# A change to a kernel

A Trainium2 kernel in raw Bass for eight cores. Each change is traced through the code before it is run; then its result is given, and at the end why.

## The inputs

From the reference program:

~~~python
D_MODEL = 1024
BATCH = 8
SEQ = 2048
DEPTH = 1
EPS = 1e-6
PLE_DIM = 256
S5_GROUP_CH = 16
S5_GROUPS = D_MODEL // 32
S5_WIDTH = S5_GROUPS * S5_GROUP_CH
S5_STATE = 64
LRU_HEAD_DIM = 64
LRU_WIDTH = D_MODEL
LRU_HEADS = LRU_WIDTH // LRU_HEAD_DIM
LRU_C = 8.0
CONV_WIDTH = 4
FFN_HIDDEN = -(-8 * D_MODEL // (3 * 256)) * 256
IN_COLS = S5_WIDTH + LRU_WIDTH + 2 * D_MODEL
def setup_inputs(seed: int = 0) -> dict:
    key = jax.random.key(seed)
    ks = jax.random.split(key, 40)
    f32 = jnp.float32
    def nrm(k, shape, scale):
        return jax.random.normal(k, shape, f32) * scale
    def gain(k, shape):
        return 1.0 + 0.01 * jax.random.normal(k, shape, f32)
    G, N, P = S5_GROUPS, S5_STATE, S5_GROUP_CH
    lam_re = -0.5 + 0.01 * jax.random.normal(ks[3], (DEPTH, G, N), f32)
    lam_im = jnp.pi * jnp.arange(N, dtype=f32)[None, None, :] + 0.01 * jax.random.normal(ks[4], (DEPTH, G, N), f32)
    log_dt = jax.random.uniform(ks[5], (DEPTH, G), f32, math.log(1e-3), math.log(1e-1))
    u_a = jax.random.uniform(ks[16], (DEPTH, LRU_WIDTH), f32, 0.9, 0.999)
    a_base = u_a ** (1.0 / LRU_C)
    lru_lambda = jnp.log(a_base) - jnp.log1p(-a_base)
    return {
        "x": nrm(ks[0], (BATCH, SEQ, D_MODEL), 1.0),
        "p": nrm(ks[1], (DEPTH, BATCH, SEQ, PLE_DIM), 1.0),
        "g_mix": gain(ks[2], (DEPTH, D_MODEL)),
        "w_in": nrm(ks[6], (DEPTH, D_MODEL, IN_COLS), D_MODEL ** -0.5),
        "b_in": nrm(ks[7], (DEPTH, IN_COLS), 0.01),
        "lam_re": lam_re,
        "lam_im": lam_im,
        "log_dt": log_dt,
        "s5_b_re": nrm(ks[8], (DEPTH, G, N, P), (2 * P) ** -0.5),
        "s5_b_im": nrm(ks[9], (DEPTH, G, N, P), (2 * P) ** -0.5),
        "s5_c_re": nrm(ks[10], (DEPTH, G, P, N), N ** -0.5),
        "s5_c_im": nrm(ks[11], (DEPTH, G, P, N), N ** -0.5),
        "s5_d": nrm(ks[12], (DEPTH, G, P), 1.0),
        "w_glu": nrm(ks[13], (DEPTH, S5_WIDTH, S5_WIDTH), S5_WIDTH ** -0.5),
        "b_glu": nrm(ks[14], (DEPTH, S5_WIDTH), 0.01),
        "conv_w": nrm(ks[15], (DEPTH, CONV_WIDTH, LRU_WIDTH), CONV_WIDTH ** -0.5),
        "conv_b": nrm(ks[17], (DEPTH, LRU_WIDTH), 0.01),
        "w_r": nrm(ks[18], (DEPTH, LRU_HEADS, LRU_HEAD_DIM, LRU_HEAD_DIM), LRU_HEAD_DIM ** -0.5),
        "b_r": nrm(ks[19], (DEPTH, LRU_HEADS, LRU_HEAD_DIM), 0.01),
        "w_i": nrm(ks[20], (DEPTH, LRU_HEADS, LRU_HEAD_DIM, LRU_HEAD_DIM), LRU_HEAD_DIM ** -0.5),
        "b_i": nrm(ks[21], (DEPTH, LRU_HEADS, LRU_HEAD_DIM), 0.01),
        "lru_lambda": lru_lambda,
        "w_a_out": nrm(ks[22], (DEPTH, S5_WIDTH, D_MODEL), S5_WIDTH ** -0.5),
        "w_b_out": nrm(ks[23], (DEPTH, LRU_WIDTH, D_MODEL), LRU_WIDTH ** -0.5),
        "w_o": nrm(ks[24], (DEPTH, D_MODEL, D_MODEL), D_MODEL ** -0.5),
        "g_ffn": gain(ks[25], (DEPTH, D_MODEL)),
        "w_ffn_gate": nrm(ks[26], (DEPTH, D_MODEL, FFN_HIDDEN), D_MODEL ** -0.5),
        "w_ffn_up": nrm(ks[27], (DEPTH, D_MODEL, FFN_HIDDEN), D_MODEL ** -0.5),
        "w_ffn_down": nrm(ks[28], (DEPTH, FFN_HIDDEN, D_MODEL), FFN_HIDDEN ** -0.5),
        "g_ple_gate": gain(ks[29], (DEPTH, D_MODEL)),
        "w_ple_gate": nrm(ks[30], (DEPTH, D_MODEL, D_MODEL), D_MODEL ** -0.5),
        "b_ple_gate": nrm(ks[31], (DEPTH, D_MODEL), 0.01),
        "w_ple": nrm(ks[32], (DEPTH, PLE_DIM, D_MODEL), PLE_DIM ** -0.5),
        "g_ple": gain(ks[33], (DEPTH, D_MODEL)),
        "g_final": gain(ks[34], (D_MODEL,)),
    }
~~~

## The kernel

This version passes the check below. Parts that the changes do not touch are left out, as marked.

~~~python
import math
from contextlib import ExitStack
import numpy as np
import concourse.bass as bass
import concourse.mybir as mybir
from concourse.bass_utils import run_bass_kernel_spmd
F32 = mybir.dt.float32
BF16 = mybir.dt.bfloat16
I32 = mybir.dt.int32
AF = mybir.ActivationFunctionType
ALU = mybir.AluOpType
D = 1024
L = 2048
TB = 512
NB = L // TB
PLE = 256
S5W = 512
FFN = 2816
T8 = 8
NCH = TB // T8
NSLOT = 9
SLOT = 2048
NTAB = 81
EPS = 1e-6
TWO_PI = float(2 * math.pi)
PI = 3.1415925
SQRT2 = float(math.sqrt(2.0))
C_BIN, C_BGLU, C_CONVW, C_CONVB, C_BR, C_BI, C_LAM, NCOL = 0, 28, 32, 64, 72, 80, 88, 96
G_MIX, G_FFN, G_PLEG, G_PLE, G_FIN = range(5)
E_UA, E_UB, E_GA, E_PA, E_GB, E_PB, E_WO, E_FF, E_DN, E_PL, E_PG, NENT = 0, 2, 6, 10, 12, 16, 20, 24, 46, 58, 59, 63
def order():
    out = []
    def add(kind, b, i=0, j=0):
        out.append((kind, b, i, j))
    add("init", 0)
    for kind, i in (("xl", 0), ("xl", 1), ("xq", 0), ("xs", 0), ("xl", 2), ("xq", 1), ("xs", 1), ("xl", 3), ("xt", 0), ("xq", 2), ("xs", 2), ("xt", 1), ("xq", 3), ("xs", 3),
                    ("xt", 2), ("xt", 3), ("ub", 0), ("ub", 1), ("k1", 0), ("lc", 0), ("ri", 0), ("lc", 1), ("ri", 1), ("ub", 2), ("k2", 0), ("lt", 0), ("lt", 1), ("ub", 3), ("lg", 0),
                    ("lc", 2), ("ri", 2), ("lc", 3), ("ri", 3), ("le", 0), ("k3", 0), ("ub", 4), ("lt", 2), ("lt", 3), ("ub", 5), ("lg", 1), ("k4", 0), ("lc", 4), ("ri", 4), ("lc", 5), ("ri", 5),
                    ("le", 1), ("ua", 0), ("ua", 1), ("bi", 0), ("ua", 2), ("ua", 3), ("bi", 1), ("lt", 4), ("lt", 5), ("ub", 6), ("ub", 7), ("k5", 0), ("lg", 2),
                    ("lc", 6), ("ri", 6), ("lc", 7), ("ri", 7), ("le", 2), ("sxm", 0), ("sxa", 0), ("sxb", 0), ("lt", 6), ("lt", 7), ("lg", 3),
                    ("sxc", 0), ("sxd", 0), ("sxm", 1), ("le", 3), ("sym", 0), ("sya", 0), ("sya", 1), ("syb", 0), ("syb", 1), ("bo", 0),
# ... lines 42 to 48 left out
    for b in range(NB):
        n = b + 1
        at = {}
        def plan(blk, table):
            for slot, kinds in table:
                at.setdefault(slot, []).extend((kind, blk, i, 0) for kind, i in kinds)
        if n < NB and b == 0:
            plan(n, (("M0", (("xq", 0), ("xq", 1), ("xs", 0), ("xl", 2), ("xs", 1), ("xl", 3))), ("M1", (("xt", 0), ("xt", 1), ("xq", 2), ("xs", 2))), ("M2", (("xq", 3), ("xs", 3), ("xt", 2))),
                     ("M3", (("xt", 3), ("ua", 0), ("ua", 1), ("bi", 0))), ("M4", (("ua", 2), ("ua", 3), ("bi", 1))), ("M5", (("ub", 0), ("ub", 1), ("lc", 0))),
                     ("M6", (("lc", 1),)), ("M7", (("ub", 2), ("ub", 3), ("ri", 0))), ("W0", (("ri", 1), ("lg", 0))), ("W1", (("lt", 0), ("lt", 1))), ("W3", (("le", 0),)),
                     ("F3", (("sxm", 0), ("lc", 2))), ("F4", (("sxa", 0), ("lc", 3))), ("F5", (("ri", 2), ("ub", 4))), ("F6", (("ri", 3), ("lt", 2), ("lt", 3), ("sxb", 0))),
                     ("F7", (("lg", 1), ("ub", 5), ("lc", 4), ("sxc", 0))), ("F8", (("lc", 5), ("sxd", 0))), ("F9", (("sym", 0), ("le", 1), ("sya", 0))),
                     ("F10", (("sya", 1), ("syb", 0), ("syb", 1), ("ri", 4), ("ub", 6))), ("F11", (("ri", 5), ("lt", 4), ("lt", 5), ("bo", 0), ("ub", 7))),
                     ("F12", (("lg", 2), ("lc", 6))), ("F13", (("lc", 7), ("sxm", 1))), ("F14", (("le", 2), ("sxa", 1))), ("F15", (("ri", 6), ("sxb", 1))), ("F16", (("ri", 7), ("lt", 6), ("lt", 7))),
                     ("F17", (("lg", 3), ("sxc", 1))), ("F18", (("sxd", 1), ("sym", 1))), ("F19", (("le", 3),)), ("F20", (("sya", 2),)), ("F21", (("sya", 3), ("syb", 2), ("syb", 3))),
                     ("D0", (("bo", 1),))))
        elif n < NB:
            plan(n, (("M1", (("sxm", 0),)), ("M2", (("sxa", 0), ("ub", 0))), ("M3", (("sxb", 0), ("ub", 1))), ("M4", (("sxc", 0), ("lc", 0))), ("M5", (("sxd", 0), ("lc", 1))),
                     ("M6", (("sym", 0), ("sya", 0), ("sya", 1), ("syb", 0), ("syb", 1))), ("M7", (("ub", 2), ("ub", 3), ("ri", 0), ("bo", 0))),
                     ("W0", (("ri", 1), ("lg", 0))), ("W1", (("lt", 0), ("lt", 1))), ("W3", (("le", 0),)),
                     ("F3", (("lc", 2),)), ("F4", (("lc", 3),)), ("F5", (("ri", 2), ("ub", 4))), ("F6", (("ri", 3), ("lt", 2), ("lt", 3))),
                     ("F7", (("lg", 1), ("ub", 5), ("lc", 4))), ("F8", (("lc", 5),)), ("F9", (("le", 1), ("ub", 6))),
                     ("F10", (("ri", 4),)), ("F11", (("ri", 5), ("lt", 4), ("lt", 5), ("ub", 7), ("sxm", 1))), ("F12", (("lg", 2), ("lc", 6), ("sxa", 1))), ("F13", (("lc", 7),)), ("F14", (("le", 2),)),
                     ("F15", (("ri", 6), ("sxb", 1))), ("F16", (("ri", 7), ("lt", 6), ("lt", 7))), ("F17", (("lg", 3), ("sxc", 1))), ("F18", (("sxd", 1), ("sym", 1))),
                     ("F19", (("le", 3),)), ("F20", (("sya", 2),)), ("F21", (("sya", 3), ("syb", 2), ("syb", 3))), ("D0", (("bo", 1),))))
        if n < NB:
            plan(n, (("D4", (("glm", 0),)), ("D5", (("gle", 0), ("glm", 1), ("gle", 1))), ("D6", (("gle", 2), ("gle", 3)))))
        if b + 2 < NB:
            plan(b + 2, (("D0", (("xl", 0), ("xl", 1))), ("D4", (("xq", 0),)), ("D5", (("xq", 1), ("xs", 0), ("xl", 2))), ("D6", (("xs", 1), ("xl", 3), ("xt", 0))), ("D7", (("xt", 1),)),
                         ("D8", (("xq", 2),)), ("D9", (("xs", 2), ("xq", 3))), ("D10", (("xs", 3), ("ga", 0), ("xt", 2))), ("D11", (("xt", 3),)),
                         ("P1", (("ua", 0), ("ua", 1), ("bi", 0))), ("P2", (("ua", 2), ("ua", 3), ("bi", 1)))))
        def beside(slot):
            out.extend(at.get(slot, []))
# ... lines 82 to 117 left out
        for c in range(3, 22):
# ... lines 119 to 122 left out
        for h in range(2):
# ... lines 124 to 128 left out
            for tt in range(4):
# ... lines 130 to 133 left out
                elif tt == 0:
                    add("nq", b, 1, 0)
                    beside("D10")
                elif tt == 1:
                    add("nq", b, 1, 1)
                    add("pe", b, 0)
                    add("pq", b, 0)
                    add("ns", b, 1, 0)
                    beside("D11")
                elif tt == 2:
                    add("nq", b, 1, 2)
                    add("ns", b, 1, 1)
                    beside("D12")
                else:
                    add("nq", b, 1, 3)
        for kind, i in (("pa", 0), ("nt", 0), ("nt", 1), ("ns", 2), ("pg", 0), ("ns", 3), ("nt", 2), ("pe", 1), ("pq", 1), ("px", 0), ("pg", 1), ("gm", 0), ("pa", 1), ("fq", 0), ("nt", 3),
                        ("pf", 0), ("pe", 2), ("pq", 2), ("px", 1), ("pg", 2), ("pa", 2), ("fq", 1), ("pf", 1), ("pe", 3), ("pq", 3), ("px", 2), ("pg", 3), ("pa", 3), ("fq", 2), ("pf", 2), ("px", 3)):
# ... lines 151 to 179 left out
SCAN_RING = ("xT", "ua", "ub", "r", "i")
def bank_table(steps):
    at, had, user = {}, [0] * 8, [None] * 8
# ... lines 183 to 185 left out
        kind = g[0]
        if kind in SCAN_RING:
# ... lines 188 to 191 left out
        if kind in ("y", "gl"):
# ... lines 193 to 195 left out
        if kind in ("wo", "pg"):
# ... lines 197 to 201 left out
        if kind in ("fg", "fu"):
            return 2 + (2 * g[2]) % 6 + (kind == "fu"), 1
        if kind in ("G", "Tp"):
            return 4 + g[1] % 4, 1
        if kind in ("gb", "pb") and g[2] == 0:
# ... lines 207 to 222 left out
def slab_table(steps):
    slabs, where, last = [], {}, []
    dn_used = 0
    def add(key, entry, n, end):
        where[key] = len(slabs)
        slabs.append((entry, n))
        last.append(end)
    for kind, b, i, j in steps:
        if kind in ("ua", "ub") and i % 2 == 0:
# ... lines 232 to 254 left out
        elif kind == "pe" and i == 0:
            add(("pT", b), -1 - b, 1024, ("e", b, 3))
            add(("pl", b), E_PL, 2048, ("e", b, 3))
            for q in range(4):
                add(("pg", b, q), E_PG + q, 2048, ("pg", b, 3))
    return slabs, where, last
ROOTS = ("xq", "nq", "pq", "fq")
def build_nc():
    nc = bass.Bass("TRN2", target_bir_lowering=False)
    def din(name, shape):
        return nc.dram_tensor(name, list(shape), F32, kind="ExternalInput").ap()
# ... lines 266 to 274 left out
    gains_d = din("gains", [5, D])
# ... lines 276 to 280 left out
    out_d = nc.dram_tensor("out", [L, D], F32, kind="ExternalOutput").ap()
    du_d = nc.dram_tensor("u_rows", [2, 256, 512], BF16).ap()
    dz_d = nc.dram_tensor("z_rows", [2, 256, 512], BF16).ap()
    steps = order()
    at = bank_table(steps)
# ... lines 286 to 290 left out
    for n, (kind, b, h, j) in enumerate(steps):
# ... lines 292 to 302 left out
    with ExitStack() as es:
        def sb(name, shape, dt):
            return es.enter_context(nc.sbuf_tensor(name, list(shape), dt))
# ... lines 306 to 320 left out
        gA = sb("gA", [128, D], F32)
        gB = sb("gB", [128, D], F32)
        gC = sb("gC", [128, D], F32)
# ... lines 324 to 336 left out
        xnf = sb("xnf", [128, 2 * D], BF16)
# ... lines 338 to 342 left out
        stat = sb("stat", [128, 20], F32)
        rcol = sb("rcol", [128, 20], F32)
        cst = sb("cst", [128, 3], F32)
        ps = es.enter_context(nc.psum_tensor("ps", [128, 8, 512], F32))
        def sem(name):
            return es.enter_context(nc.semaphore("s_" + name))
# ... lines 349 to 351 left out
        dn_pe = sem("dn_pe")
        dcol_d, dset, dident, dgate, dglu = sem("dcol_d"), sem("dset"), sem("dident"), sem("dgate"), sem("dglu")
        dgA, dgB, dgC = sem("dgA"), sem("dgB"), sem("dgC")
# ... lines 355 to 365 left out
        nq_a, ns_v, mrg_v = sem("nq_a"), sem("ns_v"), sem("mrg_v")
        pq_a, pg_a, px_v, fq_a, pf_v = sem("pq_a"), sem("pg_a"), sem("px_v"), sem("fq_a"), sem("pf_v")
# ... lines 368 to 373 left out
        hid_f = hid[:].bitcast(F32)
        E = hid[:, 0:7680]
        Cre, Cim = hid_f[:, 3840:4096], hid_f[:, 4096:4352]
        CB = hid[:, 8704:9728]
# ... lines 378 to 384 left out
        SET_A = 12
        SET_V = {"init": 15, "lam": 17, "logm": 18, "theta": 23, "theta8": 28, "ang": 30, "angle": 34, "mag": 36, "cos": 39,
                 "pow": 42, "cprime": 65, "E": 71}
        SET_P = 16
        def S(i):
            return stmp[:, i * 512:(i + 1) * 512]
        def F(i, n=1):
            return ftmp[:, i * 512:(i + n) * 512]
        def g(i):
            return near_f[:, 1024 + 16 * i:1024 + 16 * i + 16]
        def blk(buf, k):
            return buf[:, k * TB:(k + 1) * TB]
        def xr_tile(tt):
            return x_res[:, tt * D:(tt + 1) * D]
        def lru_buf(b, m, q):
            lent = hm[(b + 1) % 2][:].bitcast(F32)
            if m % 2 == 0:
                return lent[:, q * 512:(q + 1) * 512]
            return lent[:, 1536:2048] if q == 0 else F(1 + q)
        def gate_tmp(q):
            return hid_f[:, 2048 + q * 512:2560 + q * 512]
        def col(c):
            return colp[:, c:c + 1]
        def hc(c):
            return hcol[:, c:c + 1]
        def pair3(ap, h):
            return ap[:, h * 512:(h + 1) * 512].rearrange("q (i c) -> q i c", c=NCH)
        def v3(ap):
            return ap.rearrange("q (i c) -> q i c", c=NCH)
        def u_groups(f):
            return U[:, (f // 2) * 1024:(f // 2 + 1) * 1024].rearrange("q (i g c) -> q i g c", g=2, c=NCH)[:, :, f % 2, :]
        def sbf(part, h):
            return s_bf[:, part * 1056 + h * 528:part * 1056 + (h + 1) * 528].rearrange("q (i c) -> q i c", c=66)
        def fill_of(group):
            _, _, last, k, _ = at[group]
            return filled[last], k + 1
        def drain_of(group):
            _, _, last, k, _ = at[group]
            return drained[last], k + 1
        def drained_by(group):
            return drained[at[group][2]]
        def bank_of(group):
            first, n = at[group][:2]
            return ps[:, first, :] if n == 1 else ps[:, first:first + 2, :].rearrange("q n c -> q (n c)")
        def n_group(b, w, tt):
            return ("wo", b, tt) if w == 0 else ("dn", b, 1, tt)
        def root_of(kind, b, i=0, j=0):
            return root_p, 2 * roots[(kind, b, i, j)] + 2
        def dgA_for_mix(b):
            return 16 if b < 3 else 48
        def dgA_for_gate(b):
            return 32 if b == 0 else 64
        @block.sync
        def sp(e):
            for kind, b, i, j in steps:
                t0 = b * TB
                if kind == "init":
                    e.dma_start(out=colp[:], in_=colp_d).then_inc(dcol_d, 16)
                    e.dma_start(out=gA[:], in_=gains_d[G_MIX:G_MIX + 1, :].broadcast_to([128, D])).then_inc(dgA, 16)
                elif kind == "k1":
                    for o, a in ((near_f[:, 1024:1072], s5p_d), (iota, iota_d), (Craw, s5c_d), (Braw, s5b_d), (dtab[:], s5d_d)):
                        e.dma_start(out=o, in_=a).then_inc(dset, 16)
                    e.dma_start(out=gB[:], in_=gains_d[G_FFN:G_FFN + 1, :].broadcast_to([128, D])).then_inc(dgB, 16)
                    e.dma_start(out=gC[:], in_=gains_d[G_FIN:G_FIN + 1, :].broadcast_to([128, D])).then_inc(dgC, 16)
                elif kind == "xl":
# ... lines 450 to 455 left out
                elif kind == "bi":
                    e.wait_ge(*drain_of(("ua", b, 2 * i + 1)))
                    if b > 0:
                        e.wait_ge(du_r[i], 128 * b)
# ... lines 460 to 476 left out
                elif kind == "xr":
                    if b == 0:
                        e.wait_ge(set_v, SET_V["E"])
                    for tt in range(4):
                        if b > 0:
                            e.wait_ge(dout[tt], 16 * b)
                        e.dma_start(out=xr_tile(tt), in_=x_d[t0 + tt * 128:t0 + (tt + 1) * 128, :]).then_inc(dxr[tt], 16)
                elif kind == "ga":
                    e.wait_ge(xs_v, 4 * (b + 1))
                    e.dma_start(out=gA[:], in_=gains_d[G_PLEG:G_PLEG + 1, :].broadcast_to([128, D])).then_inc(dgA, 16)
                elif kind == "ffm" and i == 3:
                    e.wait_ge(ns_v, 8 * b + 4)
                    e.dma_start(out=gB[:], in_=gains_d[G_PLE:G_PLE + 1, :].broadcast_to([128, D])).then_inc(dgB, 16)
                elif kind == "gm" and b + 3 < NB:
                    e.wait_ge(ns_v, 8 * b + 8)
                    e.dma_start(out=gA[:], in_=gains_d[G_MIX:G_MIX + 1, :].broadcast_to([128, D])).then_inc(dgA, 16)
                elif kind == "pf":
                    e.wait_ge(pf_v, 4 * b + i + 1)
                    e.dma_start(out=out_d[t0 + i * 128:t0 + (i + 1) * 128, :], in_=xr_tile(i)).then_inc(dout[i], 16)
                    if i == 2 and b + 1 < NB:
                        e.wait_ge(*drain_of(("e", b, 3)))
                        e.dma_start(out=gB[:], in_=gains_d[G_FFN:G_FFN + 1, :].broadcast_to([128, D])).then_inc(dgB, 16)
            for tt in range(4):
                e.wait_ge(dout[tt], 16 * NB)
        @block.gpsimd
        def pool(e):
            def issue(n):
                if n >= NSLOT:
                    end = slab_end[n - NSLOT]
                    if isinstance(end, int):
                        e.wait_ge(dn_pe, end)
                    else:
                        e.wait_ge(*fill_of(end))
                entry, size = slabs[n]
                src = wall_d[entry] if entry >= 0 else p_d[-1 - entry]
                e.dma_start(out=slots[n % NSLOT][:, 0:size], in_=src[:, 0:size]).then_inc(dslab[n % NSLOT], 16)
            done = 0
            def chain():
                nonlocal done
                if done:
                    e.wait_ge(set_p, done)
                done += 1
            def root(ready, c):
                e.wait_ge(*ready)
                e.tensor_scalar(out=rcol[:, c:c + 1], in0=stat[:, c:c + 1], scalar1=1.0 / D, scalar2=EPS, op0=ALU.mult, op1=ALU.add).then_inc(root_p, 1)
                e.wait_ge(root_p, 2 * roots[steps[n]] + 1)
                e.tensor_tensor(out=rcol[:, c:c + 1], in0=rcol[:, c:c + 1], in1=half_col, op=ALU.pow).then_inc(root_p, 1)
# ... lines 524 to 537 left out
                        def rows(a):
                            return a[:, 128 * h:128 * h + 128].rearrange("q (i p) -> q i p", p=16).unsqueeze(2).broadcast_to([128, 8, 8, 16])
                        def power(a):
                            return a[:, 128 * h:128 * h + 128].rearrange("q (i d) -> q i d", d=16)[:, :, 0:8].unsqueeze(3).broadcast_to([128, 8, 8, 16])
                        def v4(a):
                            return a.rearrange("q (i t p) -> q i t p", t=8, p=16)
# ... lines 544 to 588 left out
            def slab(key):
                n = slab_of[key]
                e.wait_ge(dslab[n % NSLOT], 16 * (n // NSLOT + 1))
                return slots[n % NSLOT]
            def bank_for(group):
                for bank, k in at[group][4]:
                    e.wait_ge(drained[bank], k)
                return bank_of(group)
            def full(group):
                return filled[at[group][2]]
            def dense(group, w, c0, step, kt, rhs):
                bank = bank_for(group)
                for k in range(kt):
                    mm = e.matmul(bank, lhsT=w[:, c0 + k * step:c0 + k * step + 128], rhs=rhs(k), start=(k == 0), stop=(k == kt - 1))
                mm.then_inc(full(group), 1)
            def turned(group, src):
                bank = bank_for(group).bitcast(BF16)
                for k in range(8):
                    mm = e.transpose(out=bank[:, k * 128:(k + 1) * 128], in_=src[:, k * 128:(k + 1) * 128], identity=ident_bf[:])
                mm.then_inc(full(group), 1)
# ... lines 609 to 760 left out
        def act(e):
            def evict(group, out, in_, func, **kw):
                e.wait_ge(*fill_of(group))
                e.activation(out=out, in_=in_, func=func, **kw).then_inc(drained_by(group), 1)
            for kind, b, i, j in steps:
# ... lines 766 to 851 left out
                elif kind == "mg":
                    if i >= 2:
                        e.wait_ge(mrg_v, 8 * b + i - 1)
                    elif b == 0 and i == 0:
                        e.wait_ge(set_p, SET_P)
                    evict(("ga", b, i), gate_tmp(2 * (i % 2)), bank_of(("ga", b, i)), AF.Tanh, bias=hc(C_BIN + 12 + i), scale=0.5)
                    evict(("gb", b, i), gate_tmp(2 * (i % 2) + 1), bank_of(("gb", b, i)), AF.Tanh, bias=hc(C_BIN + 20 + i), scale=0.5)
                elif kind == "nq":
                    w = 4 + 4 * i + j
                    if j >= 2:
                        e.wait_ge(*fill_of(("nT", b, i, j - 2)))
                    elif i == 1:
                        e.wait_ge(*fill_of(("nT", b, 0, j + 2)))
                    elif b > 0:
                        e.wait_ge(*fill_of(("nT", b - 1, 1, j + 2)))
                    e.wait_ge(*drain_of(n_group(b, i, j)))
                    e.activation(out=xnf[:, (j % 2) * D:(j % 2 + 1) * D], in_=xr_tile(j), func=AF.Square, accum_out=stat[:, w:w + 1]).then_inc(nq_a, 1)
                elif kind == "nt":
                    evict(("nT", b, i, j), h2[:].rearrange("q (k t) -> q k t", t=TB)[:, :, j * 128:(j + 1) * 128],
                          bank_of(("nT", b, i, j)).bitcast(BF16).rearrange("q (k t) -> q k t", t=128), AF.Copy)
                elif kind == "ffe":
                    if i >= 2:
                        e.wait_ge(*drain_of(("fu", b, i - 2)))
                    elif b > 0:
                        e.wait_ge(px_v, 4 * b)
                    evict(("fg", b, i), F(i % 2), bank_of(("fg", b, i)), AF.Silu)
                elif kind == "pq":
                    k = 4 * b + i
                    if i == 0:
                        e.wait_ge(glu_v, 4 * min(b + 2, NB))
                    if k > 0:
                        e.wait_ge(pq_a, k)
                    e.wait_ge(*fill_of(("e", b, i)))
                    e.activation(out=F(2).bitcast(BF16), in_=bank_of(("e", b, i)), func=AF.Square, accum_out=stat[:, 12 + i:13 + i]).then_inc(pq_a, 1)
                elif kind == "pg":
                    e.wait_ge(*fill_of(("pg", b, i)))
                    e.activation(out=bank_of(("pg", b, i)), in_=bank_of(("pg", b, i)), func=AF.Tanh, scale=0.5).then_inc(pg_a, 1)
                elif kind == "fq":
                    k = 4 * b + i
                    if k > 0:
                        e.wait_ge(fq_a, k)
                    e.wait_ge(px_v, k + 1)
                    e.activation(out=F(3).bitcast(BF16), in_=xr_tile(i), func=AF.Square, accum_out=stat[:, 16 + i:17 + i]).then_inc(fq_a, 1)
        @block.vector
        def dve(e):
            done = 0
            def chain():
                nonlocal done
                if done:
                    e.wait_ge(set_v, done)
                done += 1
            def zero(ap, value=0.0):
                nonlocal done
                e.memset(ap, value).then_inc(set_v, 1)
                done += 1
            def tt_(out, a, c, op=ALU.mult):
                chain()
                e.tensor_tensor(out=out, in0=a, in1=c, op=op).then_inc(set_v, 1)
            def ts_(out, a, s1, s2=None, op0=ALU.mult, op1=None):
                chain()
                if op1 is None:
                    e.tensor_scalar(out=out, in0=a, scalar1=s1, scalar2=None, op0=op0).then_inc(set_v, 1)
                else:
                    e.tensor_scalar(out=out, in0=a, scalar1=s1, scalar2=s2, op0=op0, op1=op1).then_inc(set_v, 1)
            def reduce_angle(dst, src, whole, part):
                ts_(whole, src, 1.0 / TWO_PI)
                chain()
                e.tensor_copy(out=part, in_=whole).then_inc(set_v, 1)
                chain()
                e.scalar_tensor_tensor(out=dst, in0=part, scalar=-TWO_PI, in1=src, op0=ALU.mult, op1=ALU.add).then_inc(set_v, 1)
                ts_(dst, dst, -PI, PI, ALU.max, ALU.min)
            def mark(name):
                assert done == SET_V[name], (name, done)
            tab3 = ang.rearrange("q (i d) -> q i d", d=NTAB)
            scr3 = scr.rearrange("q (i d) -> q i d", d=NTAB)
            for kind, b, i, j in steps:
# ... lines 928 to 1021 left out
                elif kind == "xs":
                    n = 4 * b + i
                    if i == 0:
                        e.wait_ge(dgA, dgA_for_mix(b))
                    e.wait_ge(*root_of("xq", b, i))
                    e.scalar_tensor_tensor(out=xn[i % 2], in0=stmp[:, (i % 2) * 1024:(i % 2 + 1) * 1024], scalar=rcol[:, i:i + 1], in1=gA[:], op0=ALU.mult, op1=ALU.mult).then_inc(xs_v, 1)
                elif kind == "lc":
                    m = 8 * b + i
# ... lines 1030 to 1033 left out
                    if m > 0:
                        e.wait_ge(conv_v, v0)
                    e.wait_ge(*drain_of(("ub", b, i)))
                    e.tensor_copy(out=ub[:, 0:3], in_=halo[:, 3 * i:3 * i + 3]).then_inc(conv_v, 1)
                    e.wait_ge(conv_v, v0 + 1)
                    e.tensor_copy(out=halo[:, 3 * i:3 * i + 3], in_=ub[:, TB:TB + 3]).then_inc(conv_v, 1)
# ... lines 1040 to 1127 left out
                elif kind == "mg":
                    ga, gb = gate_tmp(2 * (i % 2)), gate_tmp(2 * (i % 2) + 1)
                    for name, gate, t in (("pa", "ga", ga), ("pb", "gb", gb)):
                        e.wait_ge(*drain_of((gate, b, i)))
                        e.wait_ge(*fill_of((name, b, i)))
                        e.scalar_tensor_tensor(out=t, in0=t, scalar=1.0, in1=bank_of((name, b, i)), op0=ALU.add, op1=ALU.mult).then_inc(drained_by((name, b, i)), 1)
                    e.wait_ge(*drain_of(("pb", b, i)))
                    e.tensor_tensor(out=blk(hid, i), in0=gb, in1=ga, op=ALU.add).then_inc(mrg_v, 1)
                elif kind == "we":
                    t = xr_tile(i)
                    e.wait_ge(dxr[i], 16 * (b + 1))
                    e.wait_ge(*fill_of(("wo", b, i)))
                    e.scalar_tensor_tensor(out=t, in0=bank_of(("wo", b, i)), scalar=0.25, in1=t, op0=ALU.mult, op1=ALU.add).then_inc(drained_by(("wo", b, i)), 1)
                elif kind == "ns":
                    w = 4 + 4 * i + j
                    if j == 0:
                        if i == 0:
                            e.wait_ge(dgB, 16 * (2 * b + 1))
                        else:
                            e.wait_ge(dgA, dgA_for_gate(b))
                    e.wait_ge(*root_of("nq", b, i, j))
                    e.scalar_tensor_tensor(out=xnf[:, (j % 2) * D:(j % 2 + 1) * D], in0=xr_tile(j), scalar=rcol[:, w:w + 1], in1=(gB if i == 0 else gA)[:], op0=ALU.mult, op1=ALU.mult).then_inc(ns_v, 1)
                elif kind == "ffe":
                    e.wait_ge(*drain_of(("fg", b, i)))
                    e.wait_ge(*fill_of(("fu", b, i)))
                    e.tensor_tensor(out=blk(hid, i), in0=F(i % 2), in1=bank_of(("fu", b, i)), op=ALU.mult).then_inc(drained_by(("fu", b, i)), 1)
                elif kind == "dne":
                    t = xr_tile(j)[:, i * 512:(i + 1) * 512]
                    e.wait_ge(ns_v, 8 * b + 4)
                    e.wait_ge(*fill_of(("dn", b, i, j)))
                    e.tensor_tensor(out=t, in0=t, in1=bank_of(("dn", b, i, j)), op=ALU.add).then_inc(drained_by(("dn", b, i, j)), 1)
                elif kind == "pa":
                    k = 4 * b + i
                    if i == 0:
                        e.wait_ge(dgB, 16 * (2 * b + 2))
                        e.wait_ge(*drain_of(("fu", b, 21)))
                    if k > 0:
                        e.wait_ge(px_v, k)
                    e.wait_ge(*root_of("pq", b, i))
                    e.scalar_tensor_tensor(out=F(0, 2), in0=bank_of(("e", b, i)), scalar=rcol[:, 12 + i:13 + i], in1=gB[:], op0=ALU.mult, op1=ALU.mult).then_inc(drained_by(("e", b, i)), 1)
                elif kind == "px":
                    k = 4 * b + i
                    et = F(0, 2)
                    e.wait_ge(*drain_of(("e", b, i)))
                    e.wait_ge(pg_a, k + 1)
                    e.scalar_tensor_tensor(out=et, in0=bank_of(("pg", b, i)), scalar=1.0, in1=et, op0=ALU.add, op1=ALU.mult).then_inc(drained_by(("pg", b, i)), 1)
                    e.wait_ge(*drain_of(("pg", b, i)))
                    e.wait_ge(*drain_of(("dn", b, 1, i)))
                    e.wait_ge(ns_v, 8 * b + 4 + i + 1)
                    e.scalar_tensor_tensor(out=xr_tile(i), in0=et, scalar=0.5, in1=xr_tile(i), op0=ALU.mult, op1=ALU.add).then_inc(px_v, 1)
                elif kind == "pf":
                    if b == 0 and i == 0:
                        e.wait_ge(dgC, 16)
                    e.wait_ge(*root_of("fq", b, i))
                    e.scalar_tensor_tensor(out=xr_tile(i), in0=xr_tile(i), scalar=rcol[:, 16 + i:17 + i], in1=gC[:], op0=ALU.mult, op1=ALU.mult).then_inc(pf_v, 1)
    return nc
def _host_layout(inp):
# ... lines 1185 to 1187 left out
    def put(c0, vec):
        v = np.asarray(vec, dtype=f).reshape(-1, 128)
        colp[:, c0:c0 + v.shape[0]] = v.T
# ... lines 1191 to 1199 left out
    def pairs(a):
        return np.ascontiguousarray(a.reshape(16, 2, 64, -1).transpose(1, 2, 0, 3).reshape(128, -1))
# ... lines 1202 to 1205 left out
    s5d = np.tile(sq(inp["s5_d"]).T, (T8, 1))
# ... lines 1207 to 1218 left out
    def cols(w, c0, n):
        return w.reshape(-1, 128, w.shape[1])[:, :, c0:c0 + n].transpose(1, 0, 2).reshape(128, -1)
# ... lines 1221 to 1224 left out
    def lay(entry, *parts):
        a = np.concatenate(parts, 1)
        wall[entry, :, :a.shape[1]] = a
# ... lines 1228 to 1267 left out
~~~

## The check

Each version is built for the chip and then run in the instruction-level simulator with its race detector on. The run must end, and the outputs must be finite and agree with the reference within bounds. A version can fail by a data race, a semaphore race, a deadlock, NaN or inf, wrong values, a read of memory that it has not written, or a refusal by the build. The simulator fills memory that was never written with NaN and refuses most reads of bytes that still belong to an earlier tile.

## Change 1, to the kernel above

~~~diff
--- before.py
+++ after.py
@@ -55,28 +55,28 @@
         if n < NB and b == 0:
             plan(n, (("M0", (("xq", 0), ("xq", 1), ("xs", 0), ("xl", 2), ("xs", 1), ("xl", 3))), ("M1", (("xt", 0), ("xt", 1), ("xq", 2), ("xs", 2))), ("M2", (("xq", 3), ("xs", 3), ("xt", 2))),
                      ("M3", (("xt", 3), ("ua", 0), ("ua", 1), ("bi", 0))), ("M4", (("ua", 2), ("ua", 3), ("bi", 1))), ("M5", (("ub", 0), ("ub", 1), ("lc", 0))),
-                     ("M6", (("lc", 1),)), ("M7", (("ub", 2), ("ub", 3), ("ri", 0))), ("W0", (("ri", 1), ("lg", 0))), ("W1", (("lt", 0), ("lt", 1))), ("W3", (("le", 0),)),
-                     ("F3", (("sxm", 0), ("lc", 2))), ("F4", (("sxa", 0), ("lc", 3))), ("F5", (("ri", 2), ("ub", 4))), ("F6", (("ri", 3), ("lt", 2), ("lt", 3), ("sxb", 0))),
-                     ("F7", (("lg", 1), ("ub", 5), ("lc", 4), ("sxc", 0))), ("F8", (("lc", 5), ("sxd", 0))), ("F9", (("sym", 0), ("le", 1), ("sya", 0))),
-                     ("F10", (("sya", 1), ("syb", 0), ("syb", 1), ("ri", 4), ("ub", 6))), ("F11", (("ri", 5), ("lt", 4), ("lt", 5), ("bo", 0), ("ub", 7))),
-                     ("F12", (("lg", 2), ("lc", 6))), ("F13", (("lc", 7), ("sxm", 1))), ("F14", (("le", 2), ("sxa", 1))), ("F15", (("ri", 6), ("sxb", 1))), ("F16", (("ri", 7), ("lt", 6), ("lt", 7))),
-                     ("F17", (("lg", 3), ("sxc", 1))), ("F18", (("sxd", 1), ("sym", 1))), ("F19", (("le", 3),)), ("F20", (("sya", 2),)), ("F21", (("sya", 3), ("syb", 2), ("syb", 3))),
-                     ("D0", (("bo", 1),))))
+                     ("M6", (("lc", 1),)), ("M7", (("ub", 2), ("ub", 3), ("ri", 0))), ("W0", (("ri", 1),)), ("W3", (("lt", 0), ("lt", 1))),
+                     ("F2", (("lg", 0), ("sxm", 0), ("lc", 2))), ("F3", (("sxa", 0), ("lc", 3))), ("F4", (("le", 0), ("ub", 4))), ("F5", (("ri", 2), ("sxb", 0))), ("F6", (("ri", 3),)),
+                     ("F7", (("lt", 2), ("lt", 3), ("lg", 1), ("ub", 5), ("lc", 4), ("sxc", 0))), ("F8", (("lc", 5), ("sxd", 0))), ("F9", (("le", 1),)),
+                     ("F10", (("ri", 4), ("ub", 6))), ("F11", (("ri", 5), ("lt", 4), ("lt", 5), ("ub", 7), ("sym", 0))),
+                     ("F12", (("sya", 0), ("sya", 1), ("lg", 2), ("lc", 6), ("syb", 0), ("syb", 1), ("bo", 0), ("sxm", 1))), ("F13", (("sxa", 1), ("lc", 7))), ("F14", (("le", 2),)), ("F15", (("ri", 6), ("sxb", 1))),
+                     ("F16", (("ri", 7), ("lt", 6), ("lt", 7))), ("F17", (("lg", 3), ("sxc", 1))), ("F18", (("sxd", 1),)), ("F19", (("le", 3),)), ("F20", (("sym", 1),)), ("F21", (("sya", 2), ("sya", 3))),
+                     ("D0", (("syb", 2), ("syb", 3), ("bo", 1)))))
         elif n < NB:
             plan(n, (("M1", (("sxm", 0),)), ("M2", (("sxa", 0), ("ub", 0))), ("M3", (("sxb", 0), ("ub", 1))), ("M4", (("sxc", 0), ("lc", 0))), ("M5", (("sxd", 0), ("lc", 1))),
-                     ("M6", (("sym", 0), ("sya", 0), ("sya", 1), ("syb", 0), ("syb", 1))), ("M7", (("ub", 2), ("ub", 3), ("ri", 0), ("bo", 0))),
-                     ("W0", (("ri", 1), ("lg", 0))), ("W1", (("lt", 0), ("lt", 1))), ("W3", (("le", 0),)),
-                     ("F3", (("lc", 2),)), ("F4", (("lc", 3),)), ("F5", (("ri", 2), ("ub", 4))), ("F6", (("ri", 3), ("lt", 2), ("lt", 3))),
-                     ("F7", (("lg", 1), ("ub", 5), ("lc", 4))), ("F8", (("lc", 5),)), ("F9", (("le", 1), ("ub", 6))),
-                     ("F10", (("ri", 4),)), ("F11", (("ri", 5), ("lt", 4), ("lt", 5), ("ub", 7), ("sxm", 1))), ("F12", (("lg", 2), ("lc", 6), ("sxa", 1))), ("F13", (("lc", 7),)), ("F14", (("le", 2),)),
-                     ("F15", (("ri", 6), ("sxb", 1))), ("F16", (("ri", 7), ("lt", 6), ("lt", 7))), ("F17", (("lg", 3), ("sxc", 1))), ("F18", (("sxd", 1), ("sym", 1))),
-                     ("F19", (("le", 3),)), ("F20", (("sya", 2),)), ("F21", (("sya", 3), ("syb", 2), ("syb", 3))), ("D0", (("bo", 1),))))
+                     ("M6", (("sym", 0), ("sya", 0), ("sya", 1), ("syb", 0), ("syb", 1))), ("M7", (("ub", 2), ("ub", 3), ("ri", 0), ("bo", 0))), ("W0", (("ri", 1),)), ("W3", (("lt", 0), ("lt", 1))),
+                     ("F2", (("lg", 0), ("lc", 2), ("sxm", 1))), ("F3", (("sxa", 1), ("lc", 3))), ("F4", (("le", 0), ("ub", 4))), ("F5", (("ri", 2), ("sxb", 1))), ("F6", (("ri", 3),)),
+                     ("F7", (("lt", 2), ("lt", 3), ("lg", 1), ("ub", 5), ("lc", 4))), ("F8", (("lc", 5), ("ub", 6))), ("F9", (("le", 1),)), ("F10", (("ri", 4), ("sxc", 1))), ("F11", (("ri", 5), ("lt", 4), ("lt", 5), ("ub", 7))),
+                     ("F12", (("lg", 2), ("lc", 6))), ("F13", (("lc", 7), ("sxd", 1))), ("F14", (("le", 2),)), ("F15", (("ri", 6),)), ("F16", (("ri", 7), ("lt", 6), ("lt", 7))), ("F17", (("lg", 3), ("sym", 1))),
+                     ("F19", (("le", 3),)), ("F20", (("sya", 2), ("sya", 3))), ("F21", (("syb", 2), ("syb", 3))), ("D0", (("bo", 1),))))
         if n < NB:
             plan(n, (("D4", (("glm", 0),)), ("D5", (("gle", 0), ("glm", 1), ("gle", 1))), ("D6", (("gle", 2), ("gle", 3)))))
         if b + 2 < NB:
             plan(b + 2, (("D0", (("xl", 0), ("xl", 1))), ("D4", (("xq", 0),)), ("D5", (("xq", 1), ("xs", 0), ("xl", 2))), ("D6", (("xs", 1), ("xl", 3), ("xt", 0))), ("D7", (("xt", 1),)),
-                         ("D8", (("xq", 2),)), ("D9", (("xs", 2), ("xq", 3))), ("D10", (("xs", 3), ("ga", 0), ("xt", 2))), ("D11", (("xt", 3),)),
+                         ("D9", (("xq", 2),)), ("D10", (("xs", 2), ("xq", 3))), ("D11", (("xs", 3), ("ga", 0), ("xt", 2))), ("P0", (("xt", 3),)),
                          ("P1", (("ua", 0), ("ua", 1), ("bi", 0))), ("P2", (("ua", 2), ("ua", 3), ("bi", 1)))))
+        for i in range(4):
+            at.setdefault(f"D{7 + i}", []).extend((("pe", b, i, 0), ("pq", b, i, 0), ("pa", b, i, 0)))
         def beside(slot):
             out.extend(at.get(slot, []))
         for i in range(8):
@@ -115,6 +115,7 @@
         add("ffh", b, 1)
         for c in range(3):
             add("ffe", b, c)
+        beside("F2")
         for c in range(3, 22):
             add("ffm", b, c)
             if c > 3:
@@ -131,23 +132,15 @@
                 add("dne", b, h, tt)
                 if h == 0:
                     beside(f"D{3 + tt}")
-                elif tt == 0:
-                    add("nq", b, 1, 0)
-                    beside("D10")
-                elif tt == 1:
-                    add("nq", b, 1, 1)
-                    add("pe", b, 0)
-                    add("pq", b, 0)
-                    add("ns", b, 1, 0)
-                    beside("D11")
-                elif tt == 2:
-                    add("nq", b, 1, 2)
-                    add("ns", b, 1, 1)
-                    beside("D12")
                 else:
-                    add("nq", b, 1, 3)
-        for kind, i in (("pa", 0), ("nt", 0), ("nt", 1), ("ns", 2), ("pg", 0), ("ns", 3), ("nt", 2), ("pe", 1), ("pq", 1), ("px", 0), ("pg", 1), ("gm", 0), ("pa", 1), ("fq", 0), ("nt", 3),
-                        ("pf", 0), ("pe", 2), ("pq", 2), ("px", 1), ("pg", 2), ("pa", 2), ("fq", 1), ("pf", 1), ("pe", 3), ("pq", 3), ("px", 2), ("pg", 3), ("pa", 3), ("fq", 2), ("pf", 2), ("px", 3)):
+                    add("nq", b, 1, tt)
+                    if tt > 0:
+                        add("ns", b, 1, tt - 1)
+                    beside(f"D{10 + tt}")
+                    if tt == 2:
+                        add("nt", b, 1, 0)
+        for kind, i in (("nt", 1), ("pg", 0), ("ns", 3), ("nt", 2), ("px", 0), ("pg", 1), ("gm", 0), ("nt", 3), ("fq", 0), ("px", 1), ("pf", 0), ("pg", 2), ("fq", 1), ("px", 2), ("pf", 1),
+                        ("pg", 3), ("fq", 2), ("pf", 2), ("px", 3)):
             if kind in ("nt", "ns"):
                 add(kind, b, 1, i)
             else:
@@ -255,6 +248,7 @@
         elif kind == "pe" and i == 0:
             add(("pT", b), -1 - b, 1024, ("e", b, 3))
             add(("pl", b), E_PL, 2048, ("e", b, 3))
+        elif kind == "pg" and i == 0:
             for q in range(4):
                 add(("pg", b, q), E_PG + q, 2048, ("pg", b, 3))
     return slabs, where, last
@@ -401,6 +395,8 @@
             if m % 2 == 0:
                 return lent[:, q * 512:(q + 1) * 512]
             return lent[:, 1536:2048] if q == 0 else F(1 + q)
+        def emb(i):
+            return F(2 * i, 2) if i < 2 else hid_f[:, (i - 2) * 1024:(i - 1) * 1024]
         def gate_tmp(q):
             return hid_f[:, 2048 + q * 512:2560 + q * 512]
         def col(c):
@@ -430,10 +426,6 @@
             return ("wo", b, tt) if w == 0 else ("dn", b, 1, tt)
         def root_of(kind, b, i=0, j=0):
             return root_p, 2 * roots[(kind, b, i, j)] + 2
-        def dgA_for_mix(b):
-            return 16 if b < 3 else 48
-        def dgA_for_gate(b):
-            return 32 if b == 0 else 64
         @block.sync
         def sp(e):
             for kind, b, i, j in steps:
@@ -445,7 +437,7 @@
                     for o, a in ((near_f[:, 1024:1072], s5p_d), (iota, iota_d), (Craw, s5c_d), (Braw, s5b_d), (dtab[:], s5d_d)):
                         e.dma_start(out=o, in_=a).then_inc(dset, 16)
                     e.dma_start(out=gB[:], in_=gains_d[G_FFN:G_FFN + 1, :].broadcast_to([128, D])).then_inc(dgB, 16)
-                    e.dma_start(out=gC[:], in_=gains_d[G_FIN:G_FIN + 1, :].broadcast_to([128, D])).then_inc(dgC, 16)
+                    e.dma_start(out=gC[:], in_=gains_d[G_PLE:G_PLE + 1, :].broadcast_to([128, D])).then_inc(dgC, 16)
                 elif kind == "xl":
                     n = 4 * b + i
                     if i < 2 and b > 0:
@@ -483,19 +475,18 @@
                         e.dma_start(out=xr_tile(tt), in_=x_d[t0 + tt * 128:t0 + (tt + 1) * 128, :]).then_inc(dxr[tt], 16)
                 elif kind == "ga":
                     e.wait_ge(xs_v, 4 * (b + 1))
-                    e.dma_start(out=gA[:], in_=gains_d[G_PLEG:G_PLEG + 1, :].broadcast_to([128, D])).then_inc(dgA, 16)
+                    e.dma_start(out=gA[:], in_=gains_d[G_FIN:G_FIN + 1, :].broadcast_to([128, D])).then_inc(dgA, 16)
                 elif kind == "ffm" and i == 3:
                     e.wait_ge(ns_v, 8 * b + 4)
-                    e.dma_start(out=gB[:], in_=gains_d[G_PLE:G_PLE + 1, :].broadcast_to([128, D])).then_inc(dgB, 16)
-                elif kind == "gm" and b + 3 < NB:
+                    e.dma_start(out=gB[:], in_=gains_d[G_PLEG:G_PLEG + 1, :].broadcast_to([128, D])).then_inc(dgB, 16)
+                elif kind == "gm" and b + 1 < NB:
                     e.wait_ge(ns_v, 8 * b + 8)
-                    e.dma_start(out=gA[:], in_=gains_d[G_MIX:G_MIX + 1, :].broadcast_to([128, D])).then_inc(dgA, 16)
+                    e.dma_start(out=gB[:], in_=gains_d[G_FFN:G_FFN + 1, :].broadcast_to([128, D])).then_inc(dgB, 16)
                 elif kind == "pf":
                     e.wait_ge(pf_v, 4 * b + i + 1)
                     e.dma_start(out=out_d[t0 + i * 128:t0 + (i + 1) * 128, :], in_=xr_tile(i)).then_inc(dout[i], 16)
-                    if i == 2 and b + 1 < NB:
-                        e.wait_ge(*drain_of(("e", b, 3)))
-                        e.dma_start(out=gB[:], in_=gains_d[G_FFN:G_FFN + 1, :].broadcast_to([128, D])).then_inc(dgB, 16)
+                    if i == 3 and b == 0:
+                        e.dma_start(out=gA[:], in_=gains_d[G_MIX:G_MIX + 1, :].broadcast_to([128, D])).then_inc(dgA, 16)
             for tt in range(4):
                 e.wait_ge(dout[tt], 16 * NB)
         @block.gpsimd
@@ -858,14 +849,15 @@
                     evict(("gb", b, i), gate_tmp(2 * (i % 2) + 1), bank_of(("gb", b, i)), AF.Tanh, bias=hc(C_BIN + 20 + i), scale=0.5)
                 elif kind == "nq":
                     w = 4 + 4 * i + j
-                    if j >= 2:
-                        e.wait_ge(*fill_of(("nT", b, i, j - 2)))
-                    elif i == 1:
-                        e.wait_ge(*fill_of(("nT", b, 0, j + 2)))
-                    elif b > 0:
-                        e.wait_ge(*fill_of(("nT", b - 1, 1, j + 2)))
+                    q = 8 * b + 4 * i + j
+                    if q > 0:
+                        e.wait_ge(nq_a, q)
+                    if i == 1:
+                        e.wait_ge(dn_pe, 6 * b + 6)
+                    elif j == 0:
+                        e.wait_ge(mrg_v, 8 * (b + 1))
                     e.wait_ge(*drain_of(n_group(b, i, j)))
-                    e.activation(out=xnf[:, (j % 2) * D:(j % 2 + 1) * D], in_=xr_tile(j), func=AF.Square, accum_out=stat[:, w:w + 1]).then_inc(nq_a, 1)
+                    e.activation(out=gate_tmp(0).bitcast(BF16), in_=xr_tile(j), func=AF.Square, accum_out=stat[:, w:w + 1]).then_inc(nq_a, 1)
                 elif kind == "nt":
                     evict(("nT", b, i, j), h2[:].rearrange("q (k t) -> q k t", t=TB)[:, :, j * 128:(j + 1) * 128],
                           bank_of(("nT", b, i, j)).bitcast(BF16).rearrange("q (k t) -> q k t", t=128), AF.Copy)
@@ -876,22 +868,21 @@
                         e.wait_ge(px_v, 4 * b)
                     evict(("fg", b, i), F(i % 2), bank_of(("fg", b, i)), AF.Silu)
                 elif kind == "pq":
-                    k = 4 * b + i
-                    if i == 0:
+                    if i == 1:
                         e.wait_ge(glu_v, 4 * min(b + 2, NB))
-                    if k > 0:
-                        e.wait_ge(pq_a, k)
+                    elif i == 0:
+                        e.wait_ge(*drain_of(("fu", b, 21)))
+                    else:
+                        e.wait_ge(dn_pe, 6 * b + 2 + i)
                     e.wait_ge(*fill_of(("e", b, i)))
-                    e.activation(out=F(2).bitcast(BF16), in_=bank_of(("e", b, i)), func=AF.Square, accum_out=stat[:, 12 + i:13 + i]).then_inc(pq_a, 1)
+                    e.activation(out=emb(i)[:, 0:512].bitcast(BF16), in_=bank_of(("e", b, i)), func=AF.Square, accum_out=stat[:, 12 + i:13 + i]).then_inc(pq_a, 1)
                 elif kind == "pg":
                     e.wait_ge(*fill_of(("pg", b, i)))
                     e.activation(out=bank_of(("pg", b, i)), in_=bank_of(("pg", b, i)), func=AF.Tanh, scale=0.5).then_inc(pg_a, 1)
                 elif kind == "fq":
                     k = 4 * b + i
-                    if k > 0:
-                        e.wait_ge(fq_a, k)
                     e.wait_ge(px_v, k + 1)
-                    e.activation(out=F(3).bitcast(BF16), in_=xr_tile(i), func=AF.Square, accum_out=stat[:, 16 + i:17 + i]).then_inc(fq_a, 1)
+                    e.activation(out=emb(i)[:, 0:512].bitcast(BF16), in_=xr_tile(i), func=AF.Square, accum_out=stat[:, 16 + i:17 + i]).then_inc(fq_a, 1)
         @block.vector
         def dve(e):
             done = 0
@@ -1021,8 +1012,8 @@
                     mark("E")
                 elif kind == "xs":
                     n = 4 * b + i
-                    if i == 0:
-                        e.wait_ge(dgA, dgA_for_mix(b))
+                    if i == 0 and b in (0, 3):
+                        e.wait_ge(dgA, 16 if b == 0 else 48)
                     e.wait_ge(*root_of("xq", b, i))
                     e.scalar_tensor_tensor(out=xn[i % 2], in0=stmp[:, (i % 2) * 1024:(i % 2 + 1) * 1024], scalar=rcol[:, i:i + 1], in1=gA[:], op0=ALU.mult, op1=ALU.mult).then_inc(xs_v, 1)
                 elif kind == "lc":
@@ -1141,12 +1132,9 @@
                 elif kind == "ns":
                     w = 4 + 4 * i + j
                     if j == 0:
-                        if i == 0:
-                            e.wait_ge(dgB, 16 * (2 * b + 1))
-                        else:
-                            e.wait_ge(dgA, dgA_for_gate(b))
+                        e.wait_ge(dgB, 16 * (2 * b + i + 1))
                     e.wait_ge(*root_of("nq", b, i, j))
-                    e.scalar_tensor_tensor(out=xnf[:, (j % 2) * D:(j % 2 + 1) * D], in0=xr_tile(j), scalar=rcol[:, w:w + 1], in1=(gB if i == 0 else gA)[:], op0=ALU.mult, op1=ALU.mult).then_inc(ns_v, 1)
+                    e.scalar_tensor_tensor(out=xnf[:, (j % 2) * D:(j % 2 + 1) * D], in0=xr_tile(j), scalar=rcol[:, w:w + 1], in1=gB[:], op0=ALU.mult, op1=ALU.mult).then_inc(ns_v, 1)
                 elif kind == "ffe":
                     e.wait_ge(*drain_of(("fg", b, i)))
                     e.wait_ge(*fill_of(("fu", b, i)))
@@ -1157,17 +1145,13 @@
                     e.wait_ge(*fill_of(("dn", b, i, j)))
                     e.tensor_tensor(out=t, in0=t, in1=bank_of(("dn", b, i, j)), op=ALU.add).then_inc(drained_by(("dn", b, i, j)), 1)
                 elif kind == "pa":
-                    k = 4 * b + i
-                    if i == 0:
-                        e.wait_ge(dgB, 16 * (2 * b + 2))
-                        e.wait_ge(*drain_of(("fu", b, 21)))
-                    if k > 0:
-                        e.wait_ge(px_v, k)
+                    if b == 0 and i == 0:
+                        e.wait_ge(dgC, 16)
                     e.wait_ge(*root_of("pq", b, i))
-                    e.scalar_tensor_tensor(out=F(0, 2), in0=bank_of(("e", b, i)), scalar=rcol[:, 12 + i:13 + i], in1=gB[:], op0=ALU.mult, op1=ALU.mult).then_inc(drained_by(("e", b, i)), 1)
+                    e.scalar_tensor_tensor(out=emb(i), in0=bank_of(("e", b, i)), scalar=rcol[:, 12 + i:13 + i], in1=gC[:], op0=ALU.mult, op1=ALU.mult).then_inc(drained_by(("e", b, i)), 1)
                 elif kind == "px":
                     k = 4 * b + i
-                    et = F(0, 2)
+                    et = emb(i)
                     e.wait_ge(*drain_of(("e", b, i)))
                     e.wait_ge(pg_a, k + 1)
                     e.scalar_tensor_tensor(out=et, in0=bank_of(("pg", b, i)), scalar=1.0, in1=et, op0=ALU.add, op1=ALU.mult).then_inc(drained_by(("pg", b, i)), 1)
@@ -1176,10 +1160,10 @@
                     e.wait_ge(ns_v, 8 * b + 4 + i + 1)
                     e.scalar_tensor_tensor(out=xr_tile(i), in0=et, scalar=0.5, in1=xr_tile(i), op0=ALU.mult, op1=ALU.add).then_inc(px_v, 1)
                 elif kind == "pf":
-                    if b == 0 and i == 0:
-                        e.wait_ge(dgC, 16)
+                    if b < 2 and i == 0:
+                        e.wait_ge(dgA, 32 * (b + 1))
                     e.wait_ge(*root_of("fq", b, i))
-                    e.scalar_tensor_tensor(out=xr_tile(i), in0=xr_tile(i), scalar=rcol[:, 16 + i:17 + i], in1=gC[:], op0=ALU.mult, op1=ALU.mult).then_inc(pf_v, 1)
+                    e.scalar_tensor_tensor(out=xr_tile(i), in0=xr_tile(i), scalar=rcol[:, 16 + i:17 + i], in1=gA[:], op0=ALU.mult, op1=ALU.mult).then_inc(pf_v, 1)
     return nc
 def _host_layout(inp):
     f = np.float32
~~~

### Trace

1. The hunks, in order.
 - `order()` for n=1 and n=2,3: `lg`, `lt`, `le`, `sx*`, `sy*`, `bo` move between slots, and a slot "F2" appears.
 - The b+2 plan: `xq`/`xs`/`xt` 2 and 3 move one slot later; `xt 3` goes to "P0".
 - New loop: `pe`, `pq`, `pa` for i=0..3 are appended at D7..D10. `beside("F2")` is added.
 - h=1 loop: `nq`, `ns tt-1`, `beside(D10+tt)`, `nt 0` at tt=2. The tail list is rewritten.
 - `slab_table`: the four `pg` slabs move from `pe 0` to `pg 0`.
 - `emb(i)`: F(0,2), F(2,2), hid_f 0..1023, hid_f 1024..2047.
 - Gains: gC holds G_PLE, gA alternates G_MIX/G_FIN, gB alternates G_FFN/G_PLEG. The dgA, dgB, dgC waits change.
 - `nq` squares into gate_tmp(0); `pq` and `fq` into emb(i); `pa` and `px` use emb(i).

2. dgA counts. init gives 16 (MIX). `ga` is planned only when b+2 < NB, so it is issued for blocks 2 and 3, at D11 of outer b=0 and b=1. Outer b=0: `ga` of block 2 waits `xs_v >= 12`, then loads G_FIN, dgA=32. `pf` b=0 waits 32(0+1)=32: met. `pf` b=0 i=3 loads G_MIX, dgA=48. `xs` block 3 waits 48. Outer b=1: `ga` with b=3 waits `xs_v >= 16`, loads G_FIN, dgA=64. `pf` b=1 waits 64. Blocks 2 and 3 keep G_FIN and need no wait. The sequence closes.

3. Does the G_MIX reload overwrite gA while `pf` of block 0 reads it? SP waits `pf_v >= 4*0+3+1 = 4` before it, so all four `pf` reads have completed. Are the `ga` loads after every `xs` reader? `xs_v >= 4(b+1)` with b=2 is 12, so blocks 0 to 2 are done; `xs` of block 3 comes in outer b=1 after 48. For b=3 no `xs` remains. Closed by those two waits.

4. Can SP deadlock on that order? `ga` sits in slot D11 after `xs 3`, which is in the same slot, and SP's only earlier waits are `xl`, `bi` and the like. `xs` 3 needs `xq` 3 (D10), earlier in the list. `pf` of block 0 comes later, in the tail. Order holds.

5. dgB counts. k1 gives 16 (FFN). `ffm 3` of b=0 waits `ns_v >= 4`, loads G_PLEG, 32. `gm` b=0 waits `ns_v >= 8`, loads FFN, 48. `ns` waits 16(2b+i+1): b=0,i=0 16; i=1 32; b=1,i=0 48; b=1,i=1 64; the last, b=3,i=1, 128. Total loads: 1 + 4 + 3 = 8, 128. `gm` is guarded by b+1<NB, so three. In the tail `gm 0` follows `ns 3`. Closed by the matching totals.

6. dgC is loaded once with G_PLE; `pa` b=0 i=0 waits 16, and DVE reads stay behind it in program order on DVE. The final gain comes from gA in `pf`. Values agree with roles: PLE normalisation uses gC, ple gate norm uses gB=PLEG, final uses G_FIN, FFN uses gB=FFN.

7. The tail of `pf`: the list has `pf` 0, 1, 2 only, then `px 3`. `fq 3` and `pf 3` must be added in left-out lines, since the old list also ended with `px 3`. Old code had `fq` 0..2, `pf` 0..2 there as well, so the same rest applies. SP's `i == 3 and b == 0` load depends on where `pf 3` lands: it must precede, on SP, nothing that needs dgA 48 earlier. `xs` of block 3 lies at D5 of outer b=1. If `pf 3` of b=0 is added after some early slot of b=1, it is still likely earlier than D5, but the line is unseen.

8. `nq` scratch: gate_tmp(0) is hid_f 2048..2559, bf16 hid 4096..5119, so blk(hid, 8) and blk(hid, 9). `mg` writes hid blocks 0..7, i.e. 0..4095. For i=0, who last touched these? ACT gate writes and DVE `mg` reads. `j == 0` waits `mrg_v >= 8(b+1)`, all eight merges done; those read `ga`. Later j are behind `nq_a >= q`, which also orders ACT's overlapping writes.

9. After `nq` i=0, DVE `ffe 8` writes hid block 8. Is that behind the Square? `ffe` waits `fu` fill, from h2, from `nt`, from `ns`, from root of `nq`, which needs `nq_a`. Transitive order closes it. For i=1, hid blocks 8 and 9 are read by the PE down matmuls. The wait is `dn_pe >= 6b+6`. The slab table uses dn_pe as integer ends and has 12 dn entries (E_DN 46 to 58); six per block fits twelve entries in pairs or one half per six.

10. What does 6b+6 mean? `pq` uses 6b+2+i, so i=2 gives 6b+4 and i=3 gives 6b+5; `nq` i=1 gives 6b+6. E_DN spans 12 entries, 2048 columns each: 22 k-tiles x 1024 columns is 22528, 11 entries, or two halves of 22x512=11264, 5.5 entries, hence six per half. `dn_used` starts at 0 in slab_table and counts; the PE increment is in left-out lines. If each half released six slabs there would be 12b, not 6b. Six per block is therefore not one increment for each slab of both halves.

11. The h=1 groups are ("dn", b, 1, tt), and `add("dne", b, h, tt)` runs in tt order. A reading consistent with 6b+2+i and 6b+6: two increments in half 0, then one per tt of h=1. Then 6b+4 means dn(1,0) and dn(1,1) done, 6b+6 all four done. Would `nq` i=1 j=0 then wait on dn(1,3), emitted after it?

12. That question is order-sensitive only across engines: PE does not follow ACT's position unless PE waits on ACT. On that reading PE at tt=0..3 of h=1 must run all four `dn` before ACT can do `nq 1 0`, while ACT is blocked. Between them in PE order are items such as `xt`, `ua` for b+2 at D9..D12, `pe`. `xt 2` at D11 needs `xs 2` on DVE, which needs `xq 2`; where `xq` runs is left out (ROOTS name implies ACT), at D9, before D10's `nq 1 0`, but `xq 3` sits at D10 after `nq 1 0`. `xs 3` and `xt 3` follow that; `xt 3` was put at P0, after the down matmuls, and `xt 2` at D11 needs only `xs 2`. This shift matches a design that accounts for the wait.

13. Slot D10+0 also carries `pe 3`, `pq 3`, `pa 3`. The `add("nq", b, 1, 0)` precedes `beside("D10")`, so ACT issues `nq 1 0` before `pq 3`. PE needs from ACT, between h=1 tt=0 and tt=3: banks. `pe 3` writes the ("e", b, 3) bank; it waits `drained` of the prior user, and `dn` (1,2) or (1,3) might reuse the bank of `e`. bank_table's `e` and `dn` lines are left out. If `dn(1,2)` waited on e drained by `pa`, itself waiting on `pq 3` behind `nq 1 0`, a cycle would close; the print does not decide it. `nt 0` at tt=2, a PE transpose needing `ns 0`, needs `nq 0`, which needs all PE increments of h=1.

14. Is that a cycle? At tt=2 the list has `nt b 1 0` before `dne` tt=3. PE's `turned(("nT", b, 1, 0))` waits `ns_v`, which waits root of `nq 1 0`, which waits `dn_pe >= 6b+6`. If the sixth increment belongs to the `dn` matmuls of tt=3 and those were emitted on PE at `dne 1 3`, PE would hang. But the lines 130 to 133 hold where `dn` matmuls are added relative to `dne`; only `add("dne", ...)` and the `elif` of step bodies show. Under the older tail the PE matmul may run ahead (for instance "dnm" for tt+1 before `dne` tt). With one step of lookahead, `dn(1,3)` is emitted at tt=2 before `dne 1 2`, so PE passes it before `nt 0`. That fits `nt 0` appearing exactly at tt=2 and not earlier. The deciding lines are left out.

15. xnf. The old `nq` waits on nT fill protected xnf from being overwritten while PE read it. Now `ns` writes xnf directly; who protects it at j>=2? Previously ACT's wait, through root, ordered `ns j` after transpose j-2. Now `ns` on DVE waits only dgB and root_of("nq", b, i, j). With `nq` j=2 no longer waiting on fill of nT j-2, `ns` j=2 writes half 0 of xnf, which PE transposes at `nt 0`.

16. Does another wait close it for i=1? DVE's order: `ns 1 0`, `ns 1 1`, then `nt 1 0` at tt=2, and `ns 1 2` at tt=3. `dne 1 3` lies between: it waits fill of ("dn", b, 1, 3). With the lookahead of step 14, that fill is before `nt 0` on PE; without it, the kernel would hang. So with that lookahead, for i=1 the transpose of xnf half 0 need not be complete when `ns 1 2` fires. `nq 1 2` waits `nq_a` and drain of dn(1,2), neither tied to nT(1,0).

17. Other routes: root on Pool waits `nq_a` for its own ready; nothing from PE's nT. `ns 1 3` writes half 1, read by `nt 1 1`; the tail lists `nt 1` then `pg 0` then `ns 3`, and DVE has no printed step between that waits a later fill (`px 0` follows `ns 3`). The `ns` branch is printed whole: `e.wait_ge(dgB, ...)`, `e.wait_ge(*root_of(...))`. So the write of xnf half 1 is not ordered after PE's transposes of nT(b,1,1).

18. Could `ns 1 3` be ordered through ACT? Its root needs `nq 1 3`, placed at tt=3 on ACT, before `nt 1`'s eviction in the tail; ACT's `nt 0` eviction at tt=2 waits `fill_of(("nT", b, 1, 0))` and precedes `nq 1 3` in ACT order. That gives nT(1,0) complete before `nq 1 3`. `nq 1 2` at tt=2 is added before `nt 0`, so it gives nothing for half 0. For `ns 1 3` the needed fill nT(1,1) is evicted after `nq 1 3`. No edge appears.

19. Half i=0 has the same loss: `nq 0 2` no longer waits nT(0,0); the order of W slots is left out, so ACT evictions might close it. For i=1 nothing printed does. The other new scratch: emb(2), emb(3) cover hid blocks 0..7, freed by dn_pe 6b+4 and 6b+5, plausible but resting on left-out increments; emb(0) waits drain of ("fu", b, 21).

20. Forecast: the riskiest finding is the `ns` write of xnf, whose nT fill waits went away with the `nq` hunk. DVE's overwrite and PE's transposed read have no printed edge between them, on every block, and the race detector sees that without needing a bad schedule. A hang from dn_pe against `nt 0` ranks second and depends on unseen lines. A data race is the forecast.

Verdict before the run: it fails with a data race (chance of passing: 23 in 100).

### Result

The version failed with a data race.

~~~text
RaceCondition: Single-core race (core 0)
WRITE(xnf) without proper synchronization with prior op READ(xnf) which is PE instruction #1005, but this WRITE is only synchronized with PE instructions through #1004.
Prior Instruction I-2548 :  PE Matmult out=[dt.bfloat16@ps_set+1024:[[8192, 128], [1, 128]]] in=[dt.bfloat16@ident_bf_set:[[128, 128], [1, 128]], dt.bfloat16@xnf_set+1024:[[2048, 128], [1, 128]]] start_tensor_calc=True stop_tensor_calc=True is_transpose=True tile_size=(128, 128) tile_position=(0, 0) 
Current Instruction I-10103 : DVE TensorScalarPtr out=[dt.bfloat16@xnf_set+1024:[[2048, 128], [1, 1024]]] in=[dt.float32@x_res_set+3072:[[4096, 128], [1, 1024]], dt.float32@rcol_set+7:[[20, 128], [1, 1]], dt.float32@gB_set:[[1024, 128], [1, 1024]]] op0=AluOpType.mult reverse0=False op1=AluOpType.mult reverse1=False apply_transpose=False is_tensor_scalar_addr=False is_scalar_tensor_tensor=True is_tensor_tensor_scan=False negate_second_output=False  update:S[s_ns_v]++1
~~~

## Trying a fix

Steps 15 and 19 found it. `rcol+7` and `x_res+3072` give i=0, j=3; DVE writes the upper half of `xnf`, and PE #1005 transposes from it. Each `ns` needs the order that the lost nT fill wait gave, best placed at the writer, for i=0, i=1 and the next block.

~~~diff
--- before.py
+++ after.py
@@ -1134,4 +1134,10 @@
                     if j == 0:
                         e.wait_ge(dgB, 16 * (2 * b + i + 1))
+                    if j >= 2:
+                        e.wait_ge(*fill_of(("nT", b, i, j - 2)))
+                    elif i == 1:
+                        e.wait_ge(*fill_of(("nT", b, 0, j + 2)))
+                    elif b > 0:
+                        e.wait_ge(*fill_of(("nT", b - 1, 1, j + 2)))
                     e.wait_ge(*root_of("nq", b, i, j))
                     e.scalar_tensor_tensor(out=xnf[:, (j % 2) * D:(j % 2 + 1) * D], in0=xr_tile(j), scalar=rcol[:, w:w + 1], in1=gB[:], op0=ALU.mult, op1=ALU.mult).then_inc(ns_v, 1)
~~~

The fill comes with the last transpose of the half's previous tile, so DVE overwrites it only afterwards. The old kernel had the same dependency through `nq` and the root. In the printed i=1 order each awaited `nt` precedes its `ns`, so no cycle shows. The run stopped early, so a later fault in the moved steps, the slab order or the `emb` buffers may still appear. Chance of passing: 77 in 100.

The patched version passed the check.

The run confirms that the three-branch wait in `ns` ends the reported race and that no later fault or hang follows in the simulator; the patched version was not run on a chip. It cures the fault and gives up no part of the change: `nq` stays free of the nT waits. "Each `ns` needs" is too wide: at b=0, i=0 the tiles j=0 and j=1 have no earlier nT, and the patch adds none there; the message shows the missing order for i=0, j=3 only. No run tested the three branches singly.

## Why change 1 failed

A buffer may be rewritten only once its earlier readers are done, and that order must reach the engine that writes. Before the change `nq` waited for the nT fill ahead of its own write into xnf, and `ns` inherited that wait through `root_of("nq", b, i, j)`.

The Trainium skill's TensorE page has matmuls finish in program order, so the increment on the last transpose covers all eight. The architecture page calls unsynchronised access to the same memory a real hazard, so a chip could transpose overwritten rows (not run).

The trace in hindsight. The forecast was right. Step 15 decided it: the `nq` hunk took the nT fill waits with it and `ns` still writes xnf. Steps 16 to 18 worked on i=1, and step 19 left i=0, where the reported pair lies, open because the W slots are left out.

Step 20's "on every block" is unproved, since the message names one pair. Step 17 does not weigh Pool's `issue`, which also waits `fill_of(end)` at positions not printed. Step 12 is wrong to place `ua` of block b+2 at D9 to D12: the plan puts it at "P1" and "P2". The "Now" in step 15's "Now `ns` writes xnf directly" misleads, since `ns` wrote xnf before the change as well; what changed is that `nq` no longer does.

Steps 10, 11 and 14, and the "would hang" of step 16, rested on left-out lines or a guess about `dn_pe` and lookahead. The patch touches none of these and passes, so the hang doubt in steps 12 to 14, the gain counts and the scratch moves close in the simulator; the patched version keeps those lines.

To carry over. When an engine's scratch write moves out of a shared buffer and its waits go too, list every later writer of that buffer that was ordered only through those waits, and check each against the buffer's readers.
